# A change to a kernel

A Trainium2 kernel in raw Bass. Each change is traced through the code before it is run; then its result is given, and at the end why.

## The inputs

From the reference program:

~~~python
D_MODEL = 1024
BATCH = 1
SEQ = 128
DEPTH = 4
DEC_BATCH = 1
DEC_SEQ = 256
PAST_LEN = 128
GRID_W = 64
N_MIXERS = 3
N_ATTN_LAYERS = (DEPTH + 2) // 3
N_POOL_LAYERS = (DEPTH + 1) // 3
N_RET_LAYERS = DEPTH // 3
HEAD_DIM = 128
N_HEADS = D_MODEL // HEAD_DIM
N_KV_HEADS = 2
Q_BLOCK = 128
ROPE_THETA = 10000.0
POOL_WINDOWS = (2, 4, 8, 16)
POOL_GROUP = D_MODEL // 4
RET_HEADS = 8
RET_DK = D_MODEL // RET_HEADS
RET_DV = 2 * RET_DK
RET_CHUNK = 128
N_GROUPS = 4
EXPERTS_PER_GROUP = 4
N_EXPERTS = N_GROUPS * EXPERTS_PER_GROUP
D_EXPERT = 256
TOP_K_IN_GROUP = 2
EPS = 1e-6
kernel_name = 'hybrid_diffusion_trunk_step'
~~~

The reference program's inputs, by name, type and shape:

~~~text
x_prompt: float32 [1, 128, 1024]
x_sample: float32 [1, 256, 1024]
cache_k: float32 [1, 2, 128, 2, 128]
cache_v: float32 [1, 2, 128, 2, 128]
state_ret: float32 [1, 1, 2, 8, 128, 256]
c: float32 [1, 1024]
c_ctx: float32 [1024]
norm1: float32 [4, 1024]
norm2: float32 [4, 1024]
w_ada: float32 [4, 1024, 6144]
b_ada: float32 [4, 6144]
attn_w_qkv: float32 [2, 1024, 1536]
attn_q_norm: float32 [2, 128]
attn_k_norm: float32 [2, 128]
attn_w_o: float32 [2, 1024, 1024]
pool_w: float32 [1, 4, 256, 256]
pool_scale: float32 [1, 1024]
ret_w_in: float32 [1, 1024, 6144]
ret_decay_logit: float32 [1, 2, 8]
ret_norm: float32 [1, 2048]
ret_w_out: float32 [1, 2048, 1024]
moe_w_router_g: float32 [4, 1024, 4]
moe_b_router_g: float32 [4, 4]
moe_w_router_e: float32 [4, 1024, 16]
moe_b_router_e: float32 [4, 16]
moe_w_gate: float32 [4, 16, 1024, 256]
moe_w_up: float32 [4, 16, 1024, 256]
moe_w_down: float32 [4, 16, 256, 1024]
norm_f: float32 [1024]
~~~

## The kernel

This version passes the check below. Parts that the changes do not touch are left out, as marked.

~~~python
from contextlib import ExitStack
import numpy as np
D = 1024
KD = D // 128
SEQ, DEC, PAST = 128, 256, 128
TILES = (SEQ + DEC) // 128
T = TILES * 128
COND = (0, 1, 1)
DEPTH = 4
HEADS, KV, HD = 8, 2, 128
NQKV = (HEADS + 2 * KV) * HD
NQK = HEADS + KV
RH, RK, RV = 8, 128, 256
GROUPS, PER = 4, 4
EXPERTS = GROUPS * PER
FE = 256
CAP = 64
SLOTS = 2 * CAP
PAIRS = EXPERTS // 2
SUB = 32
ROWS = PAIRS + 1
# ... lines 22 to 29 left out
WIDE_P = 6 * D // WIDE
WINDOWS = (2, 4, 8, 16)
REACH = max(WINDOWS) // 2
RING = 6
DUOS = PAIRS // 2
PIECES = KD // 2
SPAN = 128 + REACH
def shape_constants():
    p = np.arange(128, dtype=np.float32)
    ident = np.eye(128, dtype=np.float32)
# ... lines 40 to 53 left out
    base = np.concatenate([ident, tri, iota, sel, tie, caps, halfpow, quad, steps, lower, first, np.broadcast_to(numbers, (128, UNITS)),
# ... lines 55 to 74 left out
    return {"k_base": base, "k_ret": ret, "k_rope": rope,
            "k_pool": np.ascontiguousarray(np.stack(pool, axis=1)).astype(np.float32)}
def expert_layouts(inputs):
    both = np.stack([np.asarray(inputs["moe_w_" + n]) for n in ("gate", "up")], axis=2)
    both = both.reshape(DEPTH, EXPERTS, 2, 2, KD // 2, 128, FE).transpose(3, 0, 1, 5, 4, 2, 6)
    down = np.asarray(inputs["moe_w_down"]).reshape(DEPTH, EXPERTS, 2, 128, 2, D // 2).transpose(0, 1, 3, 4, 2, 5)
    return {"gate_up_halves": np.ascontiguousarray(both).reshape(2, DEPTH, EXPERTS, 128, KD * FE),
            "down_rows": np.ascontiguousarray(down).reshape(DEPTH, EXPERTS, 128, 2 * D)}
# ... lines 83 to 85 left out
def build_trunk(nc, A, O, depth=DEPTH):
# ... lines 87 to 91 left out
    PE, V, S, G = nc.tensor, nc.vector, nc.scalar, nc.gpsimd
    size = lambda shape: 4 * int(np.prod(shape))
    top = [-(-nc.sbuf_base // 64) * 64]
    def place(name, shape, dt=F, at=None):
        off = top[0] if at is None else at
        if at is None:
            top[0] = off + -(-size(shape) // 32) * 32
        return nc.alloc_sbuf_tensor_at(name, [128] + list(shape), dt, offset=off), off + -(-size(shape) // 32) * 32
    def keep(name, shape, dt=F):
        return place(name, shape, dt)[0]
    x = keep("x", [TILES, D])
    ring_at = top[0]
    panel = [keep(f"panel{i}", [KD, 512]) for i in range(4)]
    gu_ring = [place(f"gate_up_weights{i}", [2, KD // 2, 2, FE], at=ring_at + i * size([KD, 512]))[0] for i in range(4)]
    dn_at = top[0]
    dn_ring = [keep(f"down_weights{i}", [2, 2, D // 2]) for i in range(4)]
    dn2_at = dn_at + 2 * size([2, D])
    ada_ring = panel[2:4] + [place("ada_panel_third", [KD, 512], at=dn_at)[0]]
    gate_at = top[0]
    gate_bc = keep("mixer_gate", [2, D])
# ... lines 112 to 132 left out
    moe_gate = keep("moe_gate", [2, D])
    Pm = keep("P", [TILES, 2 * SLOTS], R)
# ... lines 135 to 139 left out
    def region(*items, start=base):
        out, at = [], start
        for name, shape, *dt in items:
            t, at = place(name, shape, *(dt or [F]), at=at)
            out.append(t)
        assert at <= nc.sbuf_usable_end, (at, nc.sbuf_usable_end)
        return out, at
    (xs_in, hT), mix0 = region(("x_scaled_in", [TILES, D]), ("hT", [KD, T]))
    (xs_mid,), _ = region(("x_scaled_mid", [TILES, D]), start=mix0 + size([NQKV]))
    def x_scaled(n, t):
        return xs_in[:, t, :] if n % 2 == 0 else xs_mid[:, t, :]
    (qkv, kT, ckv, rope), att0 = region(
        ("qkv", [TILES, NQKV]), ("kT", [KV, 512]), ("cache_rows", [2, KV * HD]), ("rope_tab", [2, 256]),
        start=mix0)
    (gqk, stat), _ = region(("qk_gain", [2, HD]), ("attn_stat", [96]), start=small_at)
    (rope_late, gqk_late), _ = region(("rope_tab_late", [2, 256]), ("qk_gain_late", [2, HD]), start=mix0 + 2 * size([TILES, D]))
    (prob, probT, ropet_late), dn_end = region(("prob", [2, 896]), ("probT", [2, 896]), ("rope_t_late", [4 * HD]), start=dn2_at)
    assert dn_end <= dn2_at + 2 * size([2, D])
    (first_qkv,), dn_end = region(("first_qkv_panel", [KD, 512]), start=dn2_at)
    assert dn_end <= dn2_at + 2 * size([2, D])
    (sqv, ropet), _ = region(("qk_sq", [NQK * HD]), ("rope_t", [NQK * HD]), start=dn2_at)
    (oT, qT), _ = region(("oT", [HEADS, T]), ("qT", [HEADS, T]))
    (row_sums,), _ = region(("row_sums", [2, 2, WIDE]), start=base + size([HEADS, T]))
    ones_strip = vecs[:, 0, 0:63]
    (pool_m,), _ = region(("pool_table", [4, 2 * SPAN]), start=mix0 + 2 * size([TILES, D]))
    (yTo, rMT), dn_end = region(("yT_odd", [RH, T]), ("ret_mask", [RH, 128]), start=dn2_at)
    assert dn_end <= dn2_at + 2 * size([2, D])
    (rqT, rkT), tmp_end = region(("ret_qT", [T]), ("ret_kT", [T]), start=tmp_at)
    assert tmp_end <= tmp_at + size([2, 512])
    (rqkv, rg, rkd, rqf, rqb, rST, rs0, rs1, rso, rof, kret), _ = region(
# ... lines 170 to 172 left out
        ("ret_o", [TILES, RV]), ("k_ret_sb", [6 * 128 + 2]), start=mix0)
    (rsm,), _ = region(("ret_small", [192]), start=small_at)
    rq, rk, rv = rqkv[:, :, 0:RK], rqkv[:, :, RK:2 * RK], rqkv[:, :, 2 * RK:512]
    (rnorm, rdf, rdb), dn_end = region(("ret_gain", [RH, RV]), ("ret_dec_f", [RH, 128]), ("ret_dec_b", [RH, 128]),
                                       start=dn_at)
    assert dn_end <= dn_at + 2 * size([2, D])
    (yTe,), _ = region(("yT_even", [RH, T]))
    (ybuf, ue, rank_u, share_u, weighted), y_end = region(("y_rows", [2, D]), ("unit_expert_hot", [UNITS, EXPERTS]),
                                                ("unit_rank", [TILES, UNITS]), ("unit_share", [TILES, UNITS]),
# ... lines 182 to 187 stand in the diff
    assert early_end <= tmp_at + size([2, 512])
    gdiff = moe_gate[:, 1, :]
    uprod = lpart[:, 0:UNITS * EXPERTS].rearrange("p (u e) -> p u e", e=EXPERTS)
    (ring,), hg_end = region(("hT_gathered", [RING, 2, 2 * SLOTS]))
    assert hg_end <= base + size([TILES, D])
    blocks = ring[:].rearrange("p (b s) c n -> p b (s c n)", b=3)
    hgt, hg_alone, more_table = ybuf[:, 1, :], gate_bc[:, 1, :].rearrange("p (k s) -> p k s", k=KD), gate_bc[:, 1, 0:T]
    (ofin,), _ = region(("y_final", [TILES, D]), start=mix0)
    y_rows = nc.dram_tensor("y_by_slot", (EXPERTS * CAP + 128, D), F, kind="Internal").ap()
    gate_rows = nc.dram_tensor("gate_rows", (2, 2, D), F, kind="Internal").ap()
    tmp_row = tmp[:].rearrange("p a n -> p (a n)")
    ytok = [tmp_row, ybuf[:, 1, :], blocks[:, 0, :], blocks[:, 1, :], tmp_row, blocks[:, 2, :]]
    ident, tri, iota = kb[:, 0:128], kb[:, 128:256], kb[:, 256:384]
    sel = kb[:, 384:386]
    tie = kb[:, 386:390]
    at = 390
    caps, at = kb[:, at:at + QUADS - 1], at + QUADS - 1
    hpow, quad, at = kb[:, at:at + 32], kb[:, at + 32:at + 64], at + 64
    steps, at = kb[:, at:at + STEPS], at + STEPS
    lower, at = kb[:, at:at + EXPERTS * EXPERTS].rearrange("p (a b) -> p a b", a=EXPERTS), at + EXPERTS * EXPERTS
    unit_first, unit_number, at = kb[:, at:at + UNITS], kb[:, at + UNITS:at + 2 * UNITS], at + 2 * UNITS
    slot0, past0, at = kb[:, at:at + EXPERTS], kb[:, at + EXPERTS:at + 2 * EXPERTS], at + 2 * EXPERTS
    in_cap, in_sub = kb[:, at:at + 1], kb[:, at + 1:at + 2]
    biasT = vT[:, 96:288]
    ps = [nc.alloc_psum_tensor(f"bank{i}", [128, 512], F) for i in range(8)]
    sems = {}
    def sem(name):
        if name not in sems:
            sems[name] = nc.alloc_semaphore(name)
        return sems[name]
# ... lines 218 to 260 left out
    ada_w = A["w_ada"].rearrange("l (k p) n -> l p k n", p=128)
    qkv_w = A["attn_w_qkv"].rearrange("l (k p) n -> l p k n", p=128)
    wo_w = A["attn_w_o"].rearrange("l (k p) n -> l p k n", p=128)
    rin_w = A["ret_w_in"].rearrange("l (k p) n -> l p k n", p=128)
    rout_w = A["ret_w_out"].rearrange("l (k p) n -> l p k n", p=128)
    gu_w, dn_w = A["gate_up_halves"], A["down_rows"]
# ... lines 267 to 298 left out
    def load_panel(sp, s, src_of, i=0, per=0):
        dst = panel[s % 2]
        parts = src_of(dst)
        for n, (d, a) in enumerate(parts):
            sp.dma_start(d, a).then_inc(sem(f"panel_landed{s % 2}"), 48 - 16 * (len(parts) - 1) if n == 0 else 16)
    LATE_PARTS = (0, 2, 1)
# ... lines 305 to 307 left out
    def panel_source(kind, l, i):
        a = l // 3
        if kind == "ada":
            if l < 3:
                return lambda d: [(d[:, KD // 2 * half:KD // 2 * (half + 1), :],
                                   A["ada_panels"][l, i, half].rearrange("p (k n) -> p k n", n=WIDE)) for half in range(2)]
            return lambda d: [(d[:, :, 0:ADA_N], ada_w[l, :, :, ds(i * ADA_N, ADA_N)])]
        if kind == "attn" and not isinstance(i, int) or kind == "attn" and i < 3:
            part = LATE_PARTS[i] if l else i
            return lambda d: [(d[:, :, :], qkv_w[a, :, :, part * 512:(part + 1) * 512])]
        if kind == "attn":
            return lambda d: [(d[:, :, :], wo_w[a, :, :, (i - 3) * 512:(i - 2) * 512])]
        if kind == "pool":
            pw = A["pool_w"][a].rearrange("g (c p) n -> p (g c) n", p=128)
# ... lines 322 to 334 left out
    P_count = lambda l, g: (DUOS + 1) * l + g + 1
    piece_count = lambda l, g, c: PIECES * (DUOS + 1) * l + PIECES * g + c + 1
    half_count = lambda l, g, c: PIECES // 2 * (DUOS + 1) * l + PIECES // 2 * g + c // 2 + 1
    pieces_in = lambda q: (q // 2 + 1, 2 * (q % 2))
    piece_slots = lambda g: SLOTS if g == DUOS else 2 * SLOTS
    def piece_place(g, c):
        if g == DUOS:
            return ring[:, RING - 2 + c // 2, :, c % 2 * SLOTS:(c % 2 + 1) * SLOTS]
        return ring[:, (PIECES * g + c) % RING]
    def slot_free(eng, l, g, c):
        s = PIECES * g + c
        if g == DUOS:
            eng.wait_ge(sem("row_gateup"), ROWS * l + 2 * (g - 1))
        elif s >= RING:
            eng.wait_ge(sem("row_gateup"), ROWS * l + 2 * ((s - RING) // PIECES) + 2)
    rows_of = lambda l, q: PAIRS // 2 * l + q // 2
# ... lines 351 to 357 left out
    def load_second_row(sp, l, before):
        ks = KD // 4
        w = gu_w[0][l, 5].rearrange("p (k a f) -> p k a f", a=2, f=FE)
        for part, (free, n, landed, by) in enumerate((("row_quarter", l + 1, "quarter_landed", 16), ("row_gateup_half", before, "gu00_landed", 32))):
            sp.wait_ge(sem(free), n)
            sp.dma_start(gu_ring[GU_OF[0][1]][:, 0, ks * part:ks * part + ks], w[:, ks * part:ks * part + ks]).then_inc(sem(landed), by)
# ... lines 364 to 374 left out
    def load_row(sp, l, q, e0, e1, ready=(None, None)):
        for half in range(2):
            for s, e in enumerate((e0, e1)):
# ... lines 378 to 380 left out
    def load_row_down(sp, l, q, e0, e1):
        for s, e in enumerate((e0, e1)):
            load_down(sp, l, e, DN_OF[q % 2][s], f"dn{q % 2}_landed")
    def load_rest(sp, l, n):
        before = ROWS * l + PAIRS - 1
        experts = [sp.value_load(unit_ids[0:1, l, i:i + 1], min_val=0, max_val=EXPERTS - 1) for i in range(n)]
        for half in range(2):
            sp.wait_ge(sem(("row_gateup_half", "row_gateup")[half]), before)
            for i, e in enumerate(experts):
# ... lines 390 to 392 left out
        for i, e in enumerate(experts):
# ... lines 394 to 396 left out
    def _(sp):
# ... lines 398 to 413 left out
        def load_first_half(sp, f, l, half):
# ... lines 415 to 417 left out
            for n, (d, a) in enumerate(parts):
                sp.dma_start(d[:, ks, :], a[:, ks, :]).then_inc(sem(name), 48 - 16 * (len(parts) - 1) if n == 0 else 16)
        def load_gates(l):
            sp.wait_ge(sem("gate_rows_stored"), 16 * (l - 1))
            for into, v, name in ((gate_bc, 0, "mixer_gate_landed"), (moe_gate, 1, "moe_gate_landed")):
                sp.dma_start(into[:], gate_rows[v:v + 1].broadcast_to([128, 2, D])).then_inc(sem(name), 16)
# ... lines 424 to 429 left out
        sp.dma_start(vecs[0:96, 0, :], A["vectors"]).then_inc(sem("const_landed"), 16)
        sp.dma_start(vecs[0:96, 1:3, :], A["b_ada"].rearrange("l (c n) -> (l c) n", n=128)
                     .rearrange("(a r) n -> r a n", a=2)).then_inc(sem("const_landed"), 16)
        sp.dma_start(kb[:], A["k_base"]).then_inc(sem("const_landed"), 16)
        sp.dma_start(x[:, 0, :], A["x_prompt"][0]).then_inc(sem("x_landed"), 16)
        sp.dma_start(x[:, 1:3, :], A["x_sample"][0].rearrange("(a p) n -> p a n", p=128)).then_inc(sem("x_landed"), 16)
# ... lines 436 to 622 left out
        at = 30 - 2 * (idx - lo)
# ... lines 624 to 885 left out
    def pe_pool_turn(pe, l, t):
# ... lines 887 to 890 left out
        for half, scaled in enumerate(("xs_dve", "xs_act")):
            pe.wait_ge(sem(scaled), TILES * n + t + 1)
            for k in range(4 * half, 4 * half + 4):
                lhs, g = xs[:, k * 128:(k + 1) * 128], k // 2
                if t == 0:
                    for lo, at in ((0, 0), (64, SPAN + REACH + 64)):
                        last = PE.matmul(ps[half][:, k % 4 * 128 + lo:k % 4 * 128 + lo + 64], lhs, pool_m[:, g, at:at + 64],
# ... lines 898 to 900 left out
                elif t == 1:
                    PE.matmul(ps[POOL_BANKS[g]][:, k % 2 * DEC:k % 2 * DEC + SPAN], lhs, pool_m[:, g, 0:SPAN],
                              start=k % 2 == 0, stop=False)
                else:
                    for lo, hi in ((0, 2 * REACH), (2 * REACH, SPAN)):
                        last = PE.matmul(ps[POOL_BANKS[g]][:, k % 2 * DEC + DEC - SPAN + lo:k % 2 * DEC + DEC - SPAN + hi], lhs,
                                         pool_m[:, g, SPAN + lo:SPAN + hi], start=False, stop=k % 2 == 1 and hi == SPAN)
                    if k % 2 == 1:
                        last.then_inc(sem("hT_ps"), 1)
    def pe_pool(pe, l):
        f, n = first_panel["mix", l], 2 * l
        pe.wait_ge(sem("table_landed"), 16)
# ... lines 913 to 918 left out
        for i, bank in enumerate((0, 1, 4)):
# ... lines 920 to 945 left out
    def pe_retention(pe, l):
# ... lines 947 to 977 left out
        def mix(h):
            atleast(pe, "ret_in_sb", 3 * h + 3)
            atleast(pe, "ret_yT_sb", 2 * h)
            for t in range(TILES):
                PE.transpose(ps[5][:, t * 128:(t + 1) * 128], rq[:, t, :], ident)
            for t in range(TILES):
                last = PE.transpose(ps[6][:, t * 128:(t + 1) * 128], rk[:, t, :], ident)
# ... lines 985 to 991 left out
            for n, t in enumerate((0, 0, 1, 2)):
# ... lines 993 to 1006 left out
        def turn_y(h):
            pe.wait_ge(sem("ret_y"), h + 1)
            for c in range(2):
                for t in range(TILES):
                    last = PE.transpose(ps[6 - c][:, t * 128:(t + 1) * 128], rof[:, t, c * 128:(c + 1) * 128], ident)
                last.then_inc(sem("ret_yT_ps"), 1)
        project_qkv(0, True)
        PE.matmul(ada_pile.rearrange("p (k w) -> p k w", k=KD), ident, cond[:, :, 0:ADA_H // KD], start=True, stop=False)
# ... lines 1015 to 1022 left out
        def output(half, part):
            s = f + 2 * RH + 2 * half + part
            panel_landed(pe, s)
            for t in range(TILES):
                if (half, part, t) == (1, 1, 2):
                    pe_turn(pe, 2 * l + 1, 0)
                for k in range(8):
                    src = (yTe, yTo)[k % 2]
                    last = PE.matmul(ps[3 * half + t][:], src[:, 4 * part + k // 2, t * 128:(t + 1) * 128],
                                     panel[s % 2][:, k, :], start=part == 0 and k == 0,
                                     stop=part == 1 and k == 7)
                if part == 1:
                    last.then_inc(sem("proj_done"), 1)
            if part == 0:
# ... lines 1037 to 1049 left out
    def pe_route(pe, l):
# ... lines 1051 to 1073 left out
        def tokens(t):
            for half in range(2):
                for k in range(4):
                    last = PE.transpose(ps[2 * t + half][:, k * 128:(k + 1) * 128],
                                        hT[:, 4 * half + k, t * 128:(t + 1) * 128], ident)
# ... lines 1079 to 1097 left out
    def pe_gather(pe, half, signal):
        for t in range(TILES):
            for n, part in enumerate((hhi, hlo)):
                last = PE.matmul(ps[half][:], Pm[:, t, 0:SLOTS], part[:, t, half * 512:half * 512 + 512],
                                 start=t == 0 and n == 0, stop=t == TILES - 1 and n == 1)
        last.then_inc(sem(signal), 1)
    def pe_gathered_T(half):
        for k in range(4):
            at = half * 512 + k * 128
            last = PE.transpose(ps[half][:, k * 128:(k + 1) * 128], hgt[:, at:at + 128], ident)
        return last
    def pe_first_piece(pe, l):
        pe.wait_ge(sem("h_hi"), 2 * TILES * (l + 1))
        if l:
            pe.wait_ge(sem("row_hg_act"), half_count(l, 0, 0) - 1)
        for n, part in enumerate((hhi, hlo)):
            for t in range(TILES):
# ... lines 1115 to 1118 left out
                else:
                    pe.wait_ge(sem("row_P"), P_count(l, 0))
                for kk in range(2):
                    last = PE.matmul(ps[0][:, 2 * SLOTS * kk:2 * SLOTS * (kk + 1)], part[:, t, kk * 128:(kk + 1) * 128], Pm[:, t, :],
                                     start=t + n + kk == 0, stop=t * n * kk == TILES - 1)
        last.then_inc(sem("row_gather"), 1)
    def pe_piece(pe, l, g, c):
        if c == 0:
            pe.wait_ge(sem("row_P"), P_count(l, g))
# ... lines 1128 to 1131 left out
        if l or g or c > 1:
            pe.wait_ge(sem(("row_hg_act", "row_hg_dve")[c % 2]), half_count(l, g, c) - 1)
        table = Pm[:, :, SLOTS:2 * SLOTS] if g == DUOS else Pm[:]
        wide = piece_slots(g)
        for kk in range(2):
            at = (2 * c + kk) * 128
            for n, part in enumerate((hhi, hlo)):
                for t in range(TILES):
                    if g == 0 and n and kk == 0:
                        pe.wait_ge(sem("h_lo"), 2 * TILES * l + TILES * (c // 2) + t + 1)
# ... lines 1142 to 1147 stand in the diff
    def pe_gateup(pe, hT_of, k, tiles, early=False):
        width = 128 // len(tiles)
        for s, w in enumerate(tiles):
            last = PE.matmul(ps[2][width * s:width * s + width, :], hT_of(k)[:, width * s:width * s + width],
                             early_half[:, k] if early and s == 0 and k < KD // 2 else gu_ring[w][:, 2 * k // KD, k % (KD // 2)],
                             start=k == 0, stop=k == KD - 1)
        return last
    def pe_act_T(pe, signal):
        for c in range(2):
            last = PE.transpose(ps[3][:, c * 128:c * 128 + 128], act[:, c * 128:(c + 1) * 128], ident)
        last.then_inc(sem(signal), 1)
    def pe_down(pe, half, tiles):
        width = 128 // len(tiles)
        for c in range(2):
            for s, w in enumerate(tiles):
# ... lines 1163 to 1165 left out
    def pe_table_T():
        for t in range(TILES):
            last = PE.transpose(ps[4][:, t * 128:(t + 1) * 128], weighted[:, t, :], ident)
# ... lines 1169 to 1174 left out
                PE.matmul(ps[2 * t + half][:], table[:, t * 128:(t + 1) * 128], y[:, half * 512:half * 512 + 512],
                          start=True, stop=True).then_inc(sem(signal), 1)
    def pe_row(pe, l, q, passes):
        n, m = ROWS * l + q, rows_of(l, q) + 1
        last_row = q == PAIRS
        gu_tiles, dn_tiles = ((2, 3, 0, 1), (0, 1, 2, 3)) if last_row else (GU_OF[q % 2], DN_OF[q % 2])
# ... lines 1181 to 1187 stand in the diff
                    pe.wait_ge(sem(f"rest_gu{2 * k // KD}_landed"), 32 * (l + 1))
                elif q == 2 and k == 0:
                    pe.wait_ge(sem("early_landed"), 16 * (l + 1))
                    pe.wait_ge(sem("quarter_landed"), 16 * (l + 1))
                else:
# ... lines 1193 to 1196 left out
                pe.wait_ge(sem("gu00_landed"), 32 * m)
            last = pe_gateup(pe, lambda k: row_hT(q, k), k, gu_tiles, q == 2)
            if q == 0 and k == KD // 4 - 1:
                last.then_inc(sem("row_quarter"), 1)
            if k == KD // 2 - 1:
# ... lines 1202 to 1208 stand in the diff
            pe_table_T().then_inc(sem("unit_PT"), 1)
        if last_row:
            if 1 <= l < depth - 1:
                pe.wait_ge(sem("mods_ready"), l + 4)
                for i in range(4):
                    v = (2, 5)[i // 2]
                    last = PE.transpose(ps[5][0:KD, i * 128:(i + 1) * 128], mods[:, v * KD:(v + 1) * KD, i % 2], ident)
                last.then_inc(sem("vectors_ps"), 1)
            pe.wait_ge(sem("units_known"), l + 1)
            passes.append(pe.value_load(extra[0:1, 2 * l + 1:2 * l + 2], min_val=0, max_val=QUADS - 1))
        pe.wait_ge(sem("row_act"), n + 1)
# ... lines 1220 to 1226 stand in the diff
            pe.wait_ge(sem("rest_dn_landed"), 32 * (l + 1))
        elif q == 2:
            pe.wait_ge(sem("down_half_landed"), 32 * (l + 1))
        else:
            pe.wait_ge(sem(f"dn{q % 2}_landed"), 32 * m)
# ... lines 1232 to 1267 left out
    def _(pe):
        pe.wait_ge(sem("const_landed"), 48)
        for a in range(3):
            last = PE.transpose(ps[0][:, a * 96:(a + 1) * 96], vecs[0:96, a, :], ident[0:96, 0:96])
# ... lines 1272 to 1279 left out
        for l in range(depth):
# ... lines 1281 to 1286 left out
            for c in range(1, PIECES):
# ... lines 1288 to 1296 left out
        for half in range(2):
            for q in range(4):
                last = PE.matmul(ps[6 + half][:, q * 128:(q + 1) * 128],
                                 vT[:, 72 + 4 * half + q:73 + 4 * half + q].broadcast_to([128, 128]), ident,
# ... lines 1301 to 1307 left out
    def _(dve):
# ... lines 1309 to 1346 left out
        def mean_square_low(n, t):
            dve.wait_ge(sem("ssq"), squares(n, t, True))
            step(V.tensor_scalar(msq[:, 4 + t:5 + t], ssq[:, 4 + t:5 + t], 1.0 / D, EPS, ALU.mult, ALU.add))
        def mean_square(n, t):
            dve.wait_ge(sem("ssq"), squares(n, t))
            if n % 2:
                V.scalar_tensor_tensor(msq[:, t:t + 1], ssq[:, t:t + 1], 1.0 / D, msq[:, 4 + t:5 + t], ALU.mult, ALU.add)\
                    .then_inc(sem("msq"), 1)
                return
            V.tensor_scalar(msq[:, t:t + 1], ssq[:, t:t + 1], 1.0 / D, EPS, ALU.mult, ALU.add).then_inc(sem("msq"), 1)
# ... lines 1357 to 1429 left out
        def attention(l):
# ... lines 1431 to 1435 left out
            for i, (h0, h1) in enumerate(((0, 4), (4, 8), (8, NQK))):
# ... lines 1437 to 1617 left out
        def retention(l):
            decay_tables()
            dve.wait_ge(sem("table_landed"), 32)
# ... lines 1621 to 1634 left out
            with dve.Fori(0, RH) as h:
# ... lines 1636 to 1645 left out
                for n, (t, d) in enumerate(((0, 0), (0, 1), (1, 0), (2, 1))):
# ... lines 1647 to 1802 left out
        def prompts(l):
# ... lines 1804 to 1807 left out
            for i in range(2):
                o = slice(CAP * i, CAP * i + CAP)
                V.tensor_tensor(latent[o, 0:PAIRS], in_cap[o, :].broadcast_to([CAP, PAIRS]),
                                prompt[o, :].rearrange("p (r i) -> p i r", i=2)[:, i, :], ALU.is_ge)
            step(V.tensor_tensor(gdiff, moe_gate[:, 1, :], moe_gate[:, 0, :], ALU.subtract))
        def unit_prompts():
# ... lines 1814 to 1817 left out
            for i in range(4):
                o = slice(SUB * i, SUB * i + SUB)
                last = V.tensor_tensor(latent[o, PAIRS:ROWS], in_sub[o, :], bound[o, i:i + 1], ALU.is_ge)
            step(last)
        def low_part(l, half, t):
            o = slice(half * 512, half * 512 + 512)
            dve.wait_ge(sem("h_hi"), 2 * (TILES * l + t) + half + 1)
            V.tensor_tensor(hlo[:, t, o], ps[2 * t + half][:], hhi[:, t, o].bitcast(F), ALU.subtract).then_inc(sem("h_lo"), 1)
# ... lines 1826 to 1842 left out
        def token_slots(l):
# ... lines 1844 to 1859 left out
            for i, oh in enumerate((oh1, oh2)):
# ... lines 1861 to 1876 left out
        def weigh(at, u, signal):
            split = lambda a: a.rearrange("p t (u c) -> p t u c", u=4)
            V.tensor_tensor(split(weighted[:]), split(Pm[:, :, at:at + SLOTS].bitcast(F)), share_u[:, :, u].unsqueeze(3).broadcast_to([128, TILES, 4, SUB]), ALU.mult)\
                .then_inc(sem(signal), 1)
        def place(into, table, u, units_n, signal, from_n=0, slots=SLOTS, by_tile=None):
            width = slots // units_n
            for t in range(TILES):
                last = V.tensor_tensor(into[:, t, :].rearrange("p (s c) -> p s c", s=units_n),
# ... lines 1885 to 1890 left out
        def row_place(l, g):
            dve.wait_ge(sem("row_gather"), piece_count(l, g - 1, PIECES - 1))
            if g < DUOS:
                place(Pm, rankm, 4 * g, 4, "row_P", 0, 2 * SLOTS)
            else:
# ... lines 1896 to 1902 stand in the diff
            if q in (2, 4, 6):
                row_place(l, q // 2 + 1)
            if q == PAIRS - 1:
                weigh(SLOTS, slice(0, 4), "unit_weights")
            dve.wait_ge(sem("row_silu"), n + 1)
# ... lines 1908 to 1919 left out
        def last_row(l):
            n = ROWS * l + PAIRS
            dve.wait_ge(sem("row_y"), 2 * n)
            step(V.scalar_tensor_tensor(grow[:], gdiff, latent[:, PAIRS:ROWS], moe_gate[:, 0, :], ALU.mult, ALU.add))
# ... lines 1924 to 1944 left out
        def more(n, p):
            bound = rt[:, 428:428 + UNITS]
            atleast(dve, "o_gather", 2 * n)
            place(Pm[:, :, 0:SLOTS], rank_u, 4 + 4 * p, 4, "o_P")
# ... lines 1949 to 2038 left out
        for l in range(depth):
# ... lines 2040 to 2056 left out
            place(Pm, rt[:, 192:240].rearrange("p (t e) -> p t e", t=TILES), 0, 4, "row_P", 1, 2 * SLOTS, "first_P")
# ... lines 2058 to 2068 left out
            for q in range(ROWS):
                if q < PAIRS:
                    row(l, q)
                else:
                    passes.append(dve.value_load(extra[0:1, 2 * l + 1:2 * l + 2], min_val=0, max_val=QUADS - 1))
                    last_row(l)
# ... lines 2075 to 2085 left out
                elif q == PAIRS - 1 and l + 1 < depth:
# ... lines 2087 to 2091 left out
    def _(act_e):
        e = act_e
        def square(n, t):
# ... lines 2095 to 2108 left out
            o = slice(512 if n % 2 else 0, D)
            into = hgt if n and n % 2 == 0 and t == 0 else x_scaled(n, t)
            S.activation(into[:, o], x[:, t, o], ACT.Square, accum_out=ssq[:, t:t + 1]).then_inc(sem("ssq"), 1)
# ... lines 2112 to 2118 left out
        def scale_high(n, t):
            e.wait_ge(sem("rstd"), TILES * n + t + 1)
            S.activation(x_scaled(n, t)[:, 512:1024], x[:, t, 512:1024], ACT.Copy, scale=rstd[:, t:t + 1])\
# ... lines 2122 to 2132 left out
        def norm(l, sub):
# ... lines 2134 to 2140 left out
            for what, t in order.split():
# ... lines 2142 to 2150 left out
                elif what == "k":
                    e.dma_start(kret[:], A["k_ret"]).then_inc(sem("ret_const"), 16)
                    e.dma_start(rsm[:, 0:16], A["ret_decay_logit"].rearrange("l a h -> l (a h)").broadcast_to([128, 16])).then_inc(sem("ret_const"), 16)
                elif what == "p":
                    e.wait_ge(sem("logit_parts_ps"), TILES * l + t + 1)
                    S.activation(lpart[:, t * 128:(t + 1) * 128], ps[2 * t + 1][:, 0:128], ACT.Copy)\
                        .then_inc(sem("logit_parts"), 1)
                elif what == "u":
                    e.wait_ge(sem("hT_ps"), 2 * TILES * n + 2)
                    for k in range(4, KD):
                        last = S.activation(hT_out(k, 0), ps[1][:, (k - 4) * 128:(k - 3) * 128], ACT.Copy, scale=mod_col(1, k, 0))
                    last.then_inc(sem("hT_act"), 1)
                elif what == "v":
                    e.wait_ge(sem("hT_ps"), 2 * TILES * n + 3 + t)
                    for k in range(2 * t, 2 * t + 2):
                        last = S.activation(hT[:, k, SEQ:T], ps[POOL_BANKS[t]][:, k % 2 * DEC:k % 2 * DEC + DEC], ACT.Copy,
# ... lines 2167 to 2179 left out
        def gate_half(done, into, i, bank):
            e.wait_ge(sem("gate_ps"), done + 1)
            S.activation(into[:, i // 2, i % 2 * 512:i % 2 * 512 + 512], ps[bank][:], ACT.Copy).then_inc(sem("gate_bc"), 1)
        def pile_copy():
            e.wait_ge(sem("ada_product"), STATIC_ADA + RH)
            e.wait_ge(sem("gate_rows_stored"), 16)
            S.activation(mpan[:, 0:ADA_H], ada_pile, ACT.Copy).then_inc(sem("ada_evac"), 1)
        def stack_copy(i):
            e.wait_ge(sem("ada_product"), STACKS[i][1])
            atleast(e, "ada_col", i)
            S.activation(mpan[:], ps[7][:], ACT.Copy).then_inc(sem("ada_evac"), 1)
        def attention(l):
            a = l // 3
            e.dma_start(ckv[:, 0, :], A["cache_k"][0, a].rearrange("s h d -> s (h d)")).then_inc(sem("cache_landed"), 16)
            e.dma_start(ckv[:, 1, :], A["cache_v"][0, a].rearrange("s h d -> s (h d)")).then_inc(sem("cache_landed"), 16)
            e.dma_start(gqk[:, 0, :], A["attn_q_norm"][a:a + 1, :].broadcast_to([128, HD])).then_inc(sem("attn_landed"), 16)
            e.dma_start(gqk[:, 1, :], A["attn_k_norm"][a:a + 1, :].broadcast_to([128, HD])).then_inc(sem("attn_landed"), 16)
            e.dma_start(rope[:], A["k_rope"]).then_inc(sem("attn_landed"), 32)
            def panel_rows(i):
                for t in range(TILES):
                    e.wait_ge(sem("proj_done"), prj_base[l] + 3 * i + t + 1)
                    S.activation(qkv[:, t, i * 512:(i + 1) * 512], ps[QKV_BANKS[i][t]][:], ACT.Copy).then_inc(sem("qkv_sb"), 1)
# ... lines 2202 to 2209 left out
            for h in range(NQK):
# ... lines 2211 to 2215 left out
                if h < HEADS:
                    S.activation(qT[:, h, :], b[:, 0:T], ACT.Copy).then_inc(sem("qkT_sb"), 1)
                else:
                    S.activation(kT[:, h - HEADS, 0:128], b[:, 0:128], ACT.Copy)
                    S.activation(kT[:, h - HEADS, 128:256], b[:, 384:512], ACT.Copy)
                    S.activation(kT[:, h - HEADS, 256:512], b[:, 128:384], ACT.Copy).then_inc(sem("qkT_sb"), 1)
# ... lines 2222 to 2225 left out
            def soft(h):
# ... lines 2227 to 2231 left out
                for u, (src, lo, hi) in enumerate(units):
# ... lines 2233 to 2235 left out
            def probs_T(h):
# ... lines 2237 to 2240 left out
                S.activation(probT[:, h % 2, 0:512], ps[4][:], ACT.Copy).then_inc(sem("probT_sb"), 1)
                e.wait_ge(sem("probT_ps"), 2 * n + 2)
                S.activation(probT[:, h % 2, 512:896], ps[5][:, 0:384], ACT.Copy).then_inc(sem("probT_sb"), 1)
# ... lines 2244 to 2246 left out
            for h in range(HEADS):
# ... lines 2248 to 2252 left out
                S.activation(oT[:, h, :], ps[6][:, 0:T], ACT.Copy).then_inc(sem("oT_sb"), 1)
                if l == 0 and h == 5:
                    stack_copy(3)
        def late_tables():
            a = (depth - 1) // 3
            e.dma_start(gqk_late[:, 0, :], A["attn_q_norm"][a:a + 1, :].broadcast_to([128, HD])).then_inc(sem("attn_landed"), 16)
            e.dma_start(gqk_late[:, 1, :], A["attn_k_norm"][a:a + 1, :].broadcast_to([128, HD])).then_inc(sem("attn_landed"), 16)
            e.dma_start(rope_late[:], A["k_rope"]).then_inc(sem("attn_landed"), 32)
        def late_attention(l):
            a = l // 3
            e.dma_start(ckv[:, 0, :], A["cache_k"][0, a].rearrange("s h d -> s (h d)")).then_inc(sem("cache_landed"), 16)
            e.dma_start(ckv[:, 1, :], A["cache_v"][0, a].rearrange("s h d -> s (h d)")).then_inc(sem("cache_landed"), 16)
            def panel_rows(i, j):
                o, t = LATE_PARTS[i] * 512, LATE_TILES[i][j]
                e.wait_ge(sem("proj_done"), prj_base[l] + 3 * i + j + 1)
                S.activation(qkv[:, t, o:o + 512], ps[LATE_BANKS[i][j]][:], ACT.Copy).then_inc(sem("qkv_sb"), 1)
            def queries(h, place, bank):
                e.wait_ge(sem("qkT_ps"), NQK * a + place)
                S.activation(late_qT(h), ps[bank][:, 0:T], ACT.Copy).then_inc(sem("qkT_sb"), 1)
            def keys(g, place):
                b = ps[g]
                e.wait_ge(sem("qkT_ps"), NQK * a + place)
                S.activation(kT[:, g, 0:128], b[:, 0:128], ACT.Copy)
                S.activation(kT[:, g, 128:256], b[:, 384:512], ACT.Copy)
                S.activation(kT[:, g, 256:512], b[:, 128:384], ACT.Copy).then_inc(sem("qkT_sb"), 1)
            def soft(h):
# ... lines 2279 to 2283 left out
                for u, (src, lo, hi) in enumerate(units):
# ... lines 2285 to 2287 left out
            def probs_T(h):
# ... lines 2289 to 2292 left out
                S.activation(probT[:, h % 2, 0:512], ps[4][:], ACT.Copy).then_inc(sem("probT_sb"), 1)
                e.wait_ge(sem("probT_ps"), 2 * n + 2)
                S.activation(probT[:, h % 2, 512:896], ps[5][:, 0:384], ACT.Copy).then_inc(sem("probT_sb"), 1)
            def output_T(h):
                e.wait_ge(sem("oT_ps"), HEADS * a + h + 1)
                S.activation(oT[:, h, :], ps[6][:, 0:T], ACT.Copy).then_inc(sem("oT_sb"), 1)
# ... lines 2299 to 2325 left out
        def retention(l):
            e.dma_start(rnorm[:].rearrange("p h v -> p (h v)"), A["ret_norm"].broadcast_to([128, RH * RV])).then_inc(sem("table_landed"), 16)
# ... lines 2328 to 2341 left out
            st_in, st_out = A["state_ret"], O["new_state_ret"]
            e.wait_ge(sem("mask_done"), RH)
            with e.Fori(0, RH) as h:
# ... lines 2345 to 2347 left out
                for t in (0, 2):
                    S.activation(rqkv[:, t, :], ps[t][:], ACT.Copy).then_inc(sem("ret_in_sb"), 1)
# ... lines 2350 to 2352 left out
                S.activation(rkT[:], ps[6][:, 0:T], ACT.Copy).then_inc(sem("ret_T_sb"), 1)
                e.wait_ge(sem("ret_U_ps"), h + 1)
                atleast(e, "state_stored", 16 * h)
                S.activation(rso[:], ps[5][:].rearrange("p (a v) -> p a v", a=2), ACT.Copy).then_inc(sem("ret_state_out"), 1)
# ... lines 2357 to 2360 left out
                for c in range(2):
                    e.wait_ge(sem("ret_yT_ps"), 2 * h + c + 1)
                    S.activation((yTe, yTo)[c][:, ds(h, 1), :].rearrange("p o t -> p (o t)"), ps[6 - c][:, 0:T], ACT.Copy)\
                        .then_inc(sem("ret_yT_sb"), 1)
            pile_copy()
        def route(l):
            if l % 3 == 2:
                atleast(e, "state_stored", 16 * RH)
            for m in range(2 * TILES):
                t, half = divmod(m, 2)
                e.wait_ge(sem("h_tokens"), 2 * TILES * l + m + 1)
                S.activation(hhi[:, t, half * 512:half * 512 + 512], ps[m][:], ACT.Copy).then_inc(sem("h_hi"), 1)
            S.preload_act_table(ACT.Exp)
        def gate_shares(l):
            e.wait_ge(sem("route_exp_in"), l + 1)
            S.activation(rt[:, 385:400], rt[:, 370:385], ACT.Exp).then_inc(sem("route_exp"), 1)
# ... lines 2377 to 2383 stand in the diff
            e.wait_ge(sem("row_gateup"), n + 1)
            if n:
                e.wait_ge(sem("row_act"), n)
            S.activation(silu[:], ps[2][:, 0:FE], ACT.Silu).then_inc(sem("row_silu"), 1)
            if q < PAIRS:
# ... lines 2389 to 2391 left out
                e.wait_ge(sem("row_down"), 2 * n)
            S.activation(actT[:], ps[3][:, 0:256].rearrange("p (c s) -> p c s", c=2), ACT.Copy).then_inc(sem("row_actT_sb"), 1)
            if q == PAIRS - 1:
                e.wait_ge(sem("unit_PT"), l + 1)
                S.activation(lpart[:], ps[4][:, 0:T], ACT.Copy).then_inc(sem("unit_PT_sb"), 1)
# ... lines 2397 to 2402 stand in the diff
                if 1 <= l < depth - 1:
                    e.wait_ge(sem("vT_sb"), l + 1)
                    e.dma_start(gate_rows.rearrange("v c (k f) -> k (v c) f", f=128), mpan[0:KD, :].rearrange("p (g f) -> p g f", f=128))\
                        .then_inc(sem("gate_rows_stored"), 16)
                return
            e.wait_ge(sem("row_y"), 2 * n + 2)
            e.dma_start(y_rows[SLOTS * q:SLOTS * q + SLOTS, :], ybuf[:, par, :]).then_inc(sem(f"y_stored{par}"), 16)
        def more(n, p):
            atleast(e, "o_gather", 2 * n + 2)
            S.activation(hgt[:, 0:512], ps[0][:], ACT.Copy)
            S.activation(hgt[:, 512:1024], ps[1][:], ACT.Copy).then_inc(sem("o_copied"), 1)
            atleast(e, "o_hT", n + 1)
            S.activation(hg_alone[:, 0:4, :], ps[0][:].rearrange("p (k s) -> p k s", k=4), ACT.Copy)
            S.activation(hg_alone[:, 4:8, :], ps[1][:].rearrange("p (k s) -> p k s", k=4), ACT.Copy).then_inc(sem("o_copied"), 1)
# ... lines 2417 to 2419 left out
            S.activation(actT[:], ps[3][:, 0:256].rearrange("p (c s) -> p c s", c=2), ACT.Copy).then_inc(sem("o_copied"), 1)
            atleast(e, "o_PT", n + 1)
            S.activation(more_table, ps[4][:, 0:T], ACT.Copy).then_inc(sem("o_copied"), 1)
# ... lines 2423 to 2432 left out
        e.dma_start(router[:], A["router"]).then_inc(sem("router_landed"), 16)
        passes = []
        for l in range(depth):
            norm(l, 0)
            if l == 0:
                attention(l)
            elif l == 3:
# ... lines 2440 to 2454 stand in the diff
        square(2 * depth, 0)
        for a in range(2):
            e.wait_ge(sem(f"y_gathered{4 + a}"), 16 * depth)
            S.activation(ytok[4 + a], ytok[4 + a], ACT.Copy, scale=rt[:, 405 + 3 * a:406 + 3 * a]).then_inc(sem("y_scaled"), 1)
        square(2 * depth, 1)
        square(2 * depth, 2)
    @block.gpsimd
    def _(pool):
# ... lines 2463 to 2493 left out
        for l in range(depth):
# ... lines 2495 to 2497 left out
            if l == 3:
                by_tile = lambda at, h0, h1, t: stat[:, at:at + 30].rearrange("p (h t) -> p h t", t=TILES)[:, h0:h1, t]
                for i, (h0, h1) in enumerate(LATE_HEADS):
                    for j, t in enumerate(LATE_TILES[i]):
# ... lines 2502 to 2504 left out
            elif l % 3 == 0:
                for i, (h0, h1) in enumerate(((0, 4), (4, 8))):
# ... lines 2507 to 2534 left out
_OUTS = {"y_prompt": (1, SEQ, D), "y_sample": (1, DEC, D), "new_cache_k": (1, 2, SEQ, KV, HD),
         "new_cache_v": (1, 2, SEQ, KV, HD), "new_state_ret": (1, 1, 2, RH, RK, RV)}
def kernel(**inputs):
# ... lines 2538 to 2545 left out
    for n, at, wide in (("g", 0, GROUPS), ("e", GROUPS, EXPERTS)):
        weights[..., at:at + wide] = np.asarray(inputs["moe_w_router_" + n]).reshape(DEPTH, KD, 128, wide).transpose(2, 0, 1, 3)
    bias = np.concatenate([np.asarray(inputs["moe_b_router_" + n]) for n in ("g", "e")], axis=1).reshape(1, -1)
    arrays["router"] = np.concatenate([weights.reshape(128, -1), np.broadcast_to(bias, (128, bias.size))], axis=1).astype(np.float32)
# ... lines 2550 to 2552 left out
    feeds, A, O = {}, {}, {}
    for n, a in arrays.items():
        feeds["in_" + n] = a
        A[n] = nc.dram_tensor("in_" + n, a.shape, mybir.dt.from_np(a.dtype), kind="ExternalInput").ap()
    for n, shape in _OUTS.items():
        O[n] = nc.dram_tensor("out_" + n, shape, mybir.dt.float32, kind="ExternalOutput").ap()
    build_trunk(nc, A, O)
    r = run(nc, [feeds], core_ids=[0])
    return tuple(r.results[0]["out_" + n] for n in _OUTS)
~~~

## The check

Each version is built for the chip and then run in the instruction-level simulator with its race detector on. The run must end, and the outputs must be finite and agree with the reference within bounds. A version can fail by a data race, a semaphore race, a deadlock, NaN or inf, wrong values, a read of memory that it has not written, or a refusal by the build. The simulator fills memory that was never written with NaN and refuses most reads of bytes that still belong to an earlier tile.

## Change 1, to the kernel above

~~~diff
--- before.py
+++ after.py
@@ -182,6 +182,7 @@
                                                 ("weighted_table", [TILES, SLOTS]), start=base + size([TILES, D]))
     assert y_end <= mix0
     (hlo, hhi), _ = region(("h_lo", [TILES, D], R), ("h_hi", [TILES, D], R), start=mix0)
+    (unit_rows,), _ = region(("unit_rows", [D]), start=mix0 + 2 * size([TILES, D]))
     (silu, act, actT), small_end = region(("silu", [FE]), ("act", [FE]), ("actT", [2, SLOTS]), start=small_at)
     assert small_end <= small_at + size([3 * FE])
     (grow, early_half), early_end = region(("gate_of_slot", [D]), ("early_half", [KD // 2, 2, FE]), start=gate_at)
@@ -1142,6 +1143,23 @@
                     last = PE.matmul(ps[c % 2][:, kk * wide:(kk + 1) * wide], part[:, t, at:at + 128], table[:, t, :],
                                      start=t == 0 and n == 0, stop=t == TILES - 1 and n == 1)
         last.then_inc(sem("row_gather"), 1)
+    def pe_unit_piece(pe, l, c):
+        if c == 0:
+            pe.wait_ge(sem("row_P"), P_count(l, DUOS))
+        pe.wait_ge(sem(("row_hg_act", "row_hg_dve")[c % 2]), half_count(l, DUOS, c) - 1)
+        if c < 2:
+            for t in range(TILES):
+                for n, part in enumerate((hhi, hlo)):
+                    last = PE.matmul(ps[c][:], Pm[:, t, SLOTS:2 * SLOTS], part[:, t, c * 512:c * 512 + 512],
+                                     start=t + n == 0, stop=t + n == TILES)
+        else:
+            for k in range(4):
+                at = (c - 2) * 512 + k * 128
+                last = PE.transpose(ps[c - 2][:, k * 128:(k + 1) * 128], unit_rows[:, at:at + 128], ident)
+        last.then_inc(sem("row_gather"), 1)
+    def unit_half(c):
+        into = ring[:, RING - 2 + c % 2].rearrange("p k (c s) -> p c k s", c=2)
+        return into, ps[c % 2][:].rearrange("p (c k s) -> p c k s", c=2, k=2)
     def row_hT(q, k):
         g, r = (DUOS, 0) if q == PAIRS else divmod(q, 2)
         return piece_place(g, k // 2)[:, k % 2, r * SLOTS:(r + 1) * SLOTS]
@@ -1181,7 +1199,9 @@
         if n:
             pe.wait_ge(sem("row_act"), n)
         for k in range(KD):
-            if q % 2 == 0 and k % 2 == 0:
+            if last_row and k % (KD // 2) == 0:
+                pe.wait_ge(sem(("row_hg_act", "row_hg_dve")[2 * k // KD]), half_count(l, DUOS, 2 + 2 * k // KD))
+            elif q % 2 == 0 and k % 2 == 0 and not last_row:
                 pe.wait_ge(sem(("row_hg_act", "row_hg_dve")[k // 2 % 2]), half_count(l, q // 2, k // 2))
             if k % (KD // 2) == 0:
                 if last_row:
@@ -1202,7 +1222,9 @@
                 last.then_inc(sem("row_gateup_half"), 1)
         last.then_inc(sem("row_gateup"), 1)
         g, c = pieces_in(q)
-        if q < PAIRS:
+        if g == DUOS:
+            pe_unit_piece(pe, l, c)
+        elif q < PAIRS:
             pe_piece(pe, l, g, c)
         if q == PAIRS - 1:
             pe.wait_ge(sem("unit_weights"), l + 1)
@@ -1220,7 +1242,9 @@
         if n:
             pe.wait_ge(sem("row_actT_sb"), n)
         pe_act_T(pe, "row_actT")
-        if q < PAIRS:
+        if g == DUOS:
+            pe_unit_piece(pe, l, c + 1)
+        elif q < PAIRS:
             pe_piece(pe, l, g, c + 1)
         pe.wait_ge(sem("row_actT_sb"), n + 1)
         if last_row:
@@ -1896,7 +1920,13 @@
                 place(Pm[:, :, SLOTS:2 * SLOTS], rank_u, 0, 4, "row_P")
         def piece_out(l, g, c):
             dve.wait_ge(sem("row_gather"), piece_count(l, g, c))
+            if g == DUOS and c < 2:
+                V.tensor_copy(unit_rows[:, 512:1024], ps[1][:]).then_inc(sem("row_hg_dve"), 1)
+                return
             slot_free(dve, l, g, c)
+            if g == DUOS:
+                V.tensor_copy(*unit_half(c)).then_inc(sem("row_hg_dve"), 1)
+                return
             V.tensor_copy(piece_place(g, c), ps[1][:, 0:2 * piece_slots(g)].rearrange("p (k n) -> p k n", k=2)).then_inc(sem("row_hg_dve"), 1)
         def row(l, q):
             n = ROWS * l + q
@@ -2377,7 +2407,13 @@
             S.preload_act_table(ACT.Silu)
         def piece_out(l, g, c):
             e.wait_ge(sem("row_gather"), piece_count(l, g, c))
+            if g == DUOS and c < 2:
+                S.activation(unit_rows[:, 0:512], ps[0][:], ACT.Copy).then_inc(sem("row_hg_act"), 1)
+                return
             slot_free(e, l, g, c)
+            if g == DUOS:
+                S.activation(*unit_half(c), ACT.Copy).then_inc(sem("row_hg_act"), 1)
+                return
             S.activation(piece_place(g, c), ps[0][:, 0:2 * piece_slots(g)].rearrange("p (k n) -> p k n", k=2), ACT.Copy).then_inc(sem("row_hg_act"), 1)
         def row(l, q, passes):
             n, par = ROWS * l + q, q % 2
@@ -2397,6 +2433,12 @@
             elif q == PAIRS and 1 <= l < depth - 1:
                 e.wait_ge(sem("vectors_ps"), l + 1)
                 S.activation(mpan[0:KD, :], ps[5][0:KD, :], ACT.Copy).then_inc(sem("vT_sb"), 1)
+            if q == PAIRS and l % 2 == 0:
+                e.wait_ge(sem("row_gather"), piece_count(l, DUOS, PIECES - 1))
+                if l:
+                    late_tables()
+                else:
+                    e.dma_start(pool_m[:], A["k_pool"]).then_inc(sem("table_landed"), 16)
             if q == PAIRS:
                 e.wait_ge(sem("units_known"), l + 1)
                 passes.append(e.value_load(extra[0:1, 2 * l + 1:2 * l + 2], min_val=0, max_val=QUADS - 1))
@@ -2440,15 +2482,11 @@
                 late_attention(l)
             elif l == 2:
                 retention(l)
-            if l == 0:
-                e.dma_start(pool_m[:], A["k_pool"]).then_inc(sem("table_landed"), 16)
             norm(l, 1)
             route(l)
             piece_out(l, 0, 0)
             piece_out(l, 0, 2)
             gate_shares(l)
-            if l == 2:
-                late_tables()
             for q in range(ROWS):
                 row(l, q, passes)
             more_quads(e, more, passes, l)
~~~

### Trace

1. The hunks, in diff order:
   - Region `unit_rows` [1024] is added at `mix0 + 2 * size([TILES, D])`.
   - `pe_unit_piece` is added (banks 0 and 1, `row_gather`), and so is `unit_half` (ring slots 4 and 5).
   - The last row's gate-up waits change from four to two.
   - Two call sites in `pe_row` switch to `pe_unit_piece` when `g == DUOS`.
   - DVE and ACT `piece_out` get unit branches.
   - The ACT last row now issues the `pool_m` load (l=0) or `late_tables` (l=2), and the two earlier issues are removed.

2. Place of `unit_rows`. `size([TILES, D])` is 4·3·1024 = 12288, so the region is mix0+24576 to mix0+28672. `h_lo` and `h_hi` fill mix0 to mix0+24576 exactly, so they do not overlap it. `pool_m` is 4·2·136·4 = 4352 bytes from the same start and ends at 28928, past `unit_rows`, so space is proven. In layer 0, qkv (18432), kT (4096) and cache rows (2048) also end at 24576. The overlaps are therefore `rope`, `pool_m`, `rope_late`/`gqk_late` and the tail of the retention region.

3. Counts. DUOS=4, PIECES=4, PAIRS=8. `pieces_in(6)` = (4,0), `pieces_in(7)` = (4,2) and `pieces_in(8)` = (5,0). So row 6 issues unit pieces 0 and 1, row 7 issues 2 and 3, and row 8 issues none. Each unit piece increments `row_gather` once, so `piece_count(0,4,c)` = 17 to 20 holds. Each evacuation increments its semaphore once on either branch. For l=0, `half_count(0,4,·)` is 9 for c=0,1 and 10 for c=2,3.

4. First trip, c=0. The wait on `row_P` is `P_count(0,4)` = 5. DVE supplies it in row 6 through `row_place(l, 4)`, which waits `row_gather` 16, the last piece of g=3, sent in row 5. The second wait is `row_hg_act` 8, the evacuation of bank 0 for (3,2). The matmul takes `Pm[:, t, SLOTS:2 * SLOTS]` as stationary, tokens by 128 slots, and 512 columns of h as moving, so the output is 128 slots by 512 fp32, one bank. The trips (t,n) run (0,0) … (2,1). Start holds only at sum 0, and stop only at sum 3, which is (2,1). One group owns the bank.
   Is `h_lo` complete? The g=0 pieces waited for it earlier on PE.

5. c=1 does the same in bank 1 with columns 512–1023 after `row_hg_dve` 8, the evacuation of (3,3). It is issued after `pe_act_T`, as the old piece was.

6. Middle trip, c=2 in row 7. The wait is `row_hg_act` 9. That is ACT's `S.activation(unit_rows[:, 0:512], ps[0][:], ACT.Copy)`, which both frees bank 0 and writes the source. The transposes read columns 0–511 only: `at = (c - 2) * 512 + k * 128` gives 0, 128, 256, 384. For c=3 the wait is `row_hg_dve` 9, DVE's copy of columns 512–1023, and the reads are 512 to 896+127. Each half waits on precisely the engine that wrote it. All 128 partitions are written, since an empty slot's zero table column yields zeros.

7. Layout out. After c=2, bank 0 holds chunks k=0..3 at k·128. `unit_half(2)` reads "p (c k s)", so chunk 2c+k goes to ring slot 4, row k, half c. The reader, `piece_place(DUOS, k//2)[:, k % 2, …]`, takes chunk 2 from slot 4, half 1, row 0. The writer puts c=1, k=0 there. Chunk 5: the reader uses `piece_place(4,2)`, slot 5, half 0, row 1; the writer for c=3 puts bank 1's chunk 1 at c=0, k=1. They agree. Both operands are [128,2,2,128] fp32, with partitions from dim 0, and PSUM is read by ACT and DVE, which may read it. The Trainium skill's PSUM page has a group's `first_mm` clear accumulation bits over the whole bank; transposes here never accumulate, so four in one bank are harmless.

8. Ring reuse. Does slot 4 or 5 still feed a row? `slot_free` for DUOS waits `row_gateup` at 9l+6. Slots 4 and 5 last held s=10 and 11, pieces 2 and 3 of g=2, read by rows 4 and 5. Six gate-ups cover both.

9. Last row waits. k=0: `row_hg_act` ≥ `half_count(l,4,2)` = 10, covering slot 4, chunks 0–3. k=4: `2 * k // KD` = 1, so `row_hg_dve` ≥ `half_count(l,4,3)` = 10, covering slot 5. Other even rows keep the old branch through `not last_row`. The finish of both evacuations is still established on PE before banks 0 and 1 are used again.

10. Could PE and the evacuators wait on each other? PE c=2 in row 7 needs ACT's copy of c=0 in row 6, which needs only `row_gather` 17. PE c=3 needs DVE's copy of c=1, which needs `row_gather` 18, sent by PE in row 6. The final copies need 19 and 20 plus six gate-ups, already past. No cycle appears; the exact place of the DVE and ACT calls within a row is left out, but the old pieces carried the same `half_count - 1` waits there.

11. Moved loads. In layer 0, ACT waits `row_gather` = `piece_count(0,4,3)` = 20 before the `pool_m` DMA. That increment sits on the last transpose reading `unit_rows`, and transposes complete in PE order, so c=2's reads are done too. The transposes waited for both writers, so the DMA is ordered after the writes as well. PE's `pe_pool` at l=1 still waits `table_landed` 16. In layer 2 the condition `l % 2 == 0` is true and nonzero, so `late_tables` runs once; layers 1 and 3 load nothing. Counts on `table_landed` and `attn_landed` are unchanged in size and order. Closure names `late_tables`, `pool_m` and `unit_half` are in scope at call time.

12. Older contents against the new writes. Layer 1: `pool_m` is read by PE before that layer's `row_gather`, which both writers wait for. Layers 0 and 3: rope tables are consumed before the heads PE transposes, earlier in PE order. Layer 2: state stores may still read the retention region; `route` makes ACT wait `state_stored` 16·RH before `h_hi`, PE waits `h_hi`, and DVE follows through `row_gather`. Entering retention after layer 1: ACT, which issues the `kret` load, has already passed layer 1's row 8, whose gate-up follows the `unit_rows` reads on PE. The retention region's exact offsets and any loads from other queues into its tail are not printed, so that is the residual.

13. Values. Gathering in rows then an fp32 transpose moves the same sums as before; no rounding step is added beyond what `pe_gathered_T` already uses.

14. Weighing: no printed line gives a fault. The riskiest new access is the table DMA over `unit_rows`, closed by `e.wait_ge(sem("row_gather"), piece_count(l, DUOS, PIECES - 1))`. The forecast is a pass, with unseen early loads into the retention tail as the chief doubt.

Verdict before the run: it passes the check (chance of passing: 86 in 100).

### Result

The version passed the check. It also gave the right result on a Trainium2 chip.

## Why change 1 passed

A near version read memory that it had not written, or went out of bounds:

~~~text
RuntimeError: Attempt to read data for sbuf tensor pool_table_107 (id: 64) accessed memory that's potentially conflicting with
  - unit_rows_135 (line 99, 
~~~

From that version to this one:

~~~diff
--- before.py
+++ after.py
@@ -2434,7 +2434,10 @@
                 e.wait_ge(sem("vectors_ps"), l + 1)
                 S.activation(mpan[0:KD, :], ps[5][0:KD, :], ACT.Copy).then_inc(sem("vT_sb"), 1)
-            if q == PAIRS and l == 2:
+            if q == PAIRS and l % 2 == 0:
                 e.wait_ge(sem("row_gather"), piece_count(l, DUOS, PIECES - 1))
-                late_tables()
+                if l:
+                    late_tables()
+                else:
+                    e.dma_start(pool_m[:], A["k_pool"]).then_inc(sem("table_landed"), 16)
             if q == PAIRS:
                 e.wait_ge(sem("units_known"), l + 1)
@@ -2480,6 +2483,4 @@
             elif l == 2:
                 retention(l)
-            if l == 0:
-                e.dma_start(pool_m[:], A["k_pool"]).then_inc(sem("table_landed"), 16)
             norm(l, 1)
             route(l)
~~~

The easiest break is the shared address. `unit_rows` fills mix0+24576 to mix0+28672 and `pool_m` runs from the same start to mix0+28928. In layer 0, the copies of the two unit pieces that row 6 gathers write `unit_rows` and row 7's transposes read it, while layer 1's `pe_pool_turn` reads `pool_m`. The table must therefore land after layer 0's last use of `unit_rows`.

The load's place in ACT's last row, behind its `row_gateup` wait, secures this, and a line that covers it again is `e.wait_ge(sem("row_gather"), piece_count(l, DUOS, PIECES - 1))`, directly ahead of the `pool_m` load. At l = 0 it waits for 20, the increment on the last transpose that reads `unit_rows`. Those transposes had already waited for both copies that write it.

The near version issued the load after layer 0's `attention(l)` and before `route`, so the two copies overwrote the table. Its message names `pool_table` as read and `unit_rows` as the conflicting tensor, and the differing lines are just that load's place. It already deferred `late_tables()` at l = 2.

The rule comes from code and message: an overlaid tensor that is read after the other's last use needs its load after that use. On a chip the near version would likely multiply by gathered rows instead of the table (not run).

The trace in hindsight. The forecast was right. Step 11 had it: the load now stands in the last row, and the wait for 20 there covers the reads and writes of `unit_rows`. It did not say what the old place would do, which the near version shows.

Recounted and holding: addresses in step 2, counts in steps 3 to 6, layout in step 7, the six gate-ups in step 8, the value 10 in step 9 for l = 0.

Step 13, "moves the same sums as before", holds too: `pe_piece` runs n outside t and `pe_unit_piece` t outside n, but a slot takes at most one token, so its hi and lo terms are added in the same order. The bounds allowed it.

Step 12 rested on left-out lines for the rope reads and the retention tail; step 10 partly for placement. The pass settles those in the simulator, and the chip run gave right values.

To carry over. When a new buffer is laid over a table that a later layer reads, check that the table's load is issued after the buffer's last read in the earlier layer, behind a wait that covers that read (here one on its own increment). Check also that the buffer's reader had waited for every writer.
